# A change to a kernel

A Trainium2 kernel in raw Bass. Each change is traced through the code before it is run; then its result is given, and at the end why.

## The inputs

From the reference program:

~~~python
D_MODEL = 1024
BATCH = 1
SEQ = 128
DEPTH = 2
DEC_BATCH = 1
DEC_SEQ = 512
PAST_LEN = 128
GRID_W = 64
N_EVEN = (DEPTH + 1) // 2
N_ODD = DEPTH // 2
D_FF = 2816
N_MOD = 9
CHUNK = 128
Q_BLOCK = 128
ROPE_BASE = 10000.0
H_A = 4
DK_A = 64
DV_A = 128
H_B = 8
HS_B = 64
LORA_W = 64
LORA_A = 64
LORA_G = 128
H_C = 4
DH_C = 128
HQ_D = 8
HKV_D = 2
HD_D = 64
WA = H_A * DV_A
WB = H_B * HS_B
WC = H_C * DH_C
WD = HQ_D * HD_D
P_A = 2 * H_A * DK_A + 2 * WA
P_B = 3 * WB + LORA_W + LORA_A + LORA_G
P_C = 3 * WC + 4 * H_C + WC
P_D = WD + 2 * HKV_D * HD_D
kernel_name = 'hybrid_bidir_diffusion_step'
~~~

The reference program's inputs, by name, type and shape:

~~~text
x_prompt: float32 [1, 128, 1024]
x_sample: float32 [1, 512, 1024]
state_ret: float32 [1, 1, 2, 4, 64, 128]
state_rwkv: float32 [1, 1, 2, 8, 64, 64]
state_mlstm_c: float32 [1, 1, 2, 4, 128, 128]
state_mlstm_n: float32 [1, 1, 2, 4, 128]
state_mlstm_m: float32 [1, 1, 2, 4]
cache_k: float32 [1, 1, 2, 128, 64]
cache_v: float32 [1, 1, 2, 128, 64]
c: float32 [1, 1024]
c_ctx: float32 [1024]
ada_w: float32 [2, 1024, 9216]
ada_b: float32 [2, 9216]
norm_g: float32 [2, 3, 1024]
ffn_w1: float32 [2, 2, 1024, 5632]
ffn_w2: float32 [2, 2, 2816, 1024]
w_in_even: float32 [1, 1024, 3328]
w_out_even: float32 [1, 1024, 1024]
ret_log_decay: float32 [1, 2, 4]
ret_gn_w: float32 [1, 512]
rwkv_mu: float32 [1, 1792]
rwkv_w0: float32 [1, 2, 512]
rwkv_w2: float32 [1, 2, 64, 512]
rwkv_a0: float32 [1, 2, 512]
rwkv_a2: float32 [1, 2, 64, 512]
rwkv_g2: float32 [1, 128, 512]
rwkv_k_k: float32 [1, 512]
rwkv_k_a: float32 [1, 512]
rwkv_r_k: float32 [1, 8, 64]
rwkv_ln_w: float32 [1, 512]
rwkv_ln_b: float32 [1, 512]
w_in_odd: float32 [1, 1024, 2832]
w_out_odd: float32 [1, 1024, 1024]
mlstm_i_bias: float32 [1, 2, 4]
mlstm_f_bias: float32 [1, 2, 4]
mlstm_norm_w: float32 [1, 512]
attn_qk_norm: float32 [1, 2, 64]
final_norm: float32 [1024]
~~~

## The kernel

This version passes the check below. Parts that the changes do not touch are left out, as marked.

~~~python
from contextlib import ExitStack
import numpy as np
import concourse.bass as bass
from concourse import mybir
F32 = mybir.dt.float32
F32R = mybir.dt.float32r
ALU = mybir.AluOpType
ACT = mybir.ActivationFunctionType
AX = mybir.AxisListType
P = 128
D_MODEL, D_FF, N_MOD, DEPTH = 1024, 2816, 9, 2
SEQ, DEC_SEQ, PAST = 128, 512, 128
NT = SEQ + DEC_SEQ
NCH = NT // P
DB = D_MODEL // P
FB = D_FF // P
HALF_F = FB // 2
RING = 4
REST = 18560
SPLITS = 2
SETS = 4
EPS = 1e-6
GRID_W, ROPE_BASE = 64, 10000.0
HS = 64
LEVELS = 7
DECAY_MAX = float(np.exp(-0.5))
PROMPT = slice(0, SEQ)
SAMPLE = slice(SEQ, NT)
LEFT = slice(0, NT // 2)
RIGHT = slice(NT // 2, NT)
PROJECTIONS = ("ret", "rwkv", "mlstm", "att")
RET_BLOCKS, RWKV_BLOCKS = 12, 14
MLSTM_BLOCKS, ATT_BLOCKS = 18, 7
def const_layout():
    r = np.arange(P)
    row, col = r[:, None], r[None, :]
    parts = {
        "ident": (row == col),
        "ones": np.ones((P, P)),
        "ones64": (row // HS == col // HS),
        "mask_f": np.concatenate([row < col, row <= col], 1),
        "mask_b": np.concatenate([row > col, row >= col], 1),
    }
    lv = []
    for b in (1 << n for n in range(LEVELS)):
        same = row // (2 * b) == col // (2 * b)
        lv.append(same & (row % (2 * b) < b) & (col % (2 * b) >= b))
    parts["merge_f"] = np.concatenate(lv, 1)
    parts["merge_b"] = np.concatenate([m.T for m in lv], 1)
    perm = np.zeros((P, P))
    for m in range(P):
        if m % 32 < 16:
            perm[m + 16, m] = -1.0
        else:
            perm[m - 16, m] = 1.0
    parts["turn"] = perm
    nf = HS // 4
    inv = (np.float32(ROPE_BASE) ** (-np.arange(nf, dtype=np.float32) / np.float32(nf))).astype(np.float32)
    t = np.arange(DEC_SEQ)
    pos = np.where((r % HS < HS // 2)[:, None], (t // GRID_W)[None, :], (t % GRID_W)[None, :]).astype(np.float32)
    ang = pos * inv[r % nf][:, None]
    parts["cos"] = np.cos(ang)
    parts["sin"] = np.sin(ang)
    parts["ahead"] = np.maximum(col - row, 0)
    parts["behind"] = np.maximum(row - col, 0)
    parts["from1"] = np.broadcast_to(col + 1, (P, P))
    parts["to1"] = np.broadcast_to(P - col, (P, P))
    parts["left_f"] = (P - 1) - row
    parts["left_b"] = row
    parts["neg_f"] = np.where(row <= col, 0.0, -1e30)
    parts["neg_b"] = np.where(row >= col, 0.0, -1e30)
    at, cols = {}, 0
    for k, v in parts.items():
        at[k] = (cols, cols + v.shape[1])
        cols += v.shape[1]
    return at, np.concatenate([np.asarray(v, np.float32) for v in parts.values()], 1)
PARAM_COLS = [("norm_g", DEPTH * 3 * DB), ("final", DB), ("ada_b", DEPTH * N_MOD * DB), ("gn_w", 4), ("mu", 14),
# ... lines 78 to 80 left out
def param_layout():
    at, cols = {}, 0
    for k, n in PARAM_COLS:
        at[k] = (cols, cols + n)
        cols += n
    return at, cols
def stages_of_layer(layer):
    mixers = [("ret", RET_BLOCKS, DB), ("rwkv", RWKV_BLOCKS, DB)] if layer == 0 else \
             [("mlstm", MLSTM_BLOCKS, DB), ("att", ATT_BLOCKS, DB)]
    def ffn(j):
        return [(f"{what}{j}{half}", n, k) for half in "ab" for what, n, k in (("up", 2 * HALF_F, DB), ("down", DB, HALF_F))]
    return [("ada", N_MOD * DB, DB), ("norm0", 1, 0)] + ffn(0) + [("norm1", 1, 0)] + mixers + \
           [("out", DB, DB), ("norm2", 1, 0)] + ffn(1)
AFTER_MIXER = {"rwkv": 4, "out": 8, "att": 4}
def build(nc, w, x_in, consts_in, params_in, lora_in, st, outs, stop=None):
    cat, _ = const_layout()
    pat, npar = param_layout()
    tile0, blk0, free0, x0, tile_cols = {}, {}, {}, {}, []
    tiles = blks = xs = 0
    freed = {"dve": SETS, "act": SETS}
    for layer in range(DEPTH):
# ... lines 102 to 106 left out
                tiles += blocks
                tile_cols += [k * P] * blocks
            blks += 1 if name == "ada" else blocks
            xs += blocks if name == "out" or name.startswith("down") else 0
    blk0[DEPTH, "norm"], free0[DEPTH, "norm"], x0[DEPTH, "norm"] = blks, dict(freed), xs
    held = {tile0[0, "rwkv"], tile0[0, "out"], tile0[1, "att"], tile0[1, "out"]}
    with ExitStack() as ctx:
        def sb(name, shape):
            return ctx.enter_context(nc.sbuf_tensor(name, shape, F32))
        def rounded(name, shape):
            return ctx.enter_context(nc.sbuf_tensor(name, shape, F32R))
        def shared(name, floats):
            with nc.sbuf_tensor(name, [P, floats], F32) as t:
                return t
        def sem(name):
            return ctx.enter_context(nc.semaphore(name))
        cst = sb("cst", [P, max(b for _, b in cat.values())])
        par = sb("par", [P, npar])
        x = sb("x", [P, DB, NT])
        lora = sb("lora", [P, 3, 512])
        mod = sb("mod", [P, N_MOD * DB, 2])
        gs = sb("gs", [P, 3, DB, 2])
        scond = sb("scond", [P, DB, 2])
        rs = sb("rs", [P, NT])
        scond_hi = rounded("scond_hi", [P, DB, 2])
        scond_lo = rounded("scond_lo", [P, DB, 2])
        h_mem = shared("h_mem", 2 * DB * NT)
        h_hi = rounded("h_hi", [P, DB, NT])
        h_lo = rounded("h_lo", [P, DB, NT])
        y = h_mem[:, 0:DB * NT].rearrange("p (a b) -> p a b", a=DB)
        TILE = HALF_F * P
        w_mem = shared("w_mem", (RING + 2 * SPLITS) * TILE)
        ring = sb("ring", [P, RING, TILE])
        w_hi = rounded("w_hi", [P, SPLITS, TILE])
        w_lo = rounded("w_lo", [P, SPLITS, TILE])
        rest = shared("rest", REST)
        g_hi = rounded("g_hi", [P, HALF_F, NT])
# ... lines 144 to 148 left out
        ps = ctx.enter_context(nc.psum_tensor("ps", [P, 8 * 512], F32))
        def C(name, rows=P):
            a, b = cat[name]
            return cst[0:rows, a:b]
        def prm(name, i=0, n=1, rows=P):
            a, _ = pat[name]
            return par[0:rows, a + i:a + i + n]
        def over(ap, n):
            return ap.unsqueeze(2).to_broadcast([ap.shape[0], ap.shape[1], n])
        def each(ap, n):
            return ap.unsqueeze(1).to_broadcast([ap.shape[0], n, ap.shape[1]])
        def pair(s):
            at = 1024 * s + 512
            return ps[:, at - NT // 2:at], ps[:, at:at + NT // 2], ps[:, at - NT // 2:at + NT // 2]
        def bank(b, lo=0, hi=512):
            return ps[:, 512 * b + lo:512 * b + hi]
        def grid(ap, *dims):
            names = "abcde"[:len(dims)]
            return ap.rearrange(f"p ({' '.join(names)}) -> p {' '.join(names)}",
                                **{k: d for k, d in zip(names[1:], dims[1:])})
        class Area:
            def __init__(self, mem, at=0, end=None):
                self.mem, self.at, self.end = mem, at, mem.shape[1] if end is None else end
            def take(self, *dims):
                n = int(np.prod(dims))
                v = self.mem[:, self.at:self.at + n]
                self.at += n
                assert self.at <= self.end, self.at
                return grid(v, *dims) if len(dims) > 1 else v
        def chunk(c):
            return slice(c * P, (c + 1) * P)
        ORDER = ([0, 1, 2, 3, 4], [0, 4, 3, 2, 1])
        loaded = sem("loaded")
        land = [sem(f"land{r}") for r in range(RING)]
        high_ready = sem("high_ready")
        split_ready = sem("split_ready")
        tiles_done = sem("tiles_done")
        norm_ready = sem("norm_ready")
        free_dve = sem("free_dve")
        free_act = sem("free_act")
        silu_ready = sem("silu_ready")
        prod_ready = sem("prod_ready")
        g_high = sem("g_high")
        gated_ready = sem("gated_ready")
        mix_high = sem("mix_high")
        mix_split = sem("mix_split")
        cond_high = sem("cond_high")
        cond_ready = sem("cond_ready")
        mod_ready = sem("mod_ready")
        x_ready = sem("x_ready")
        sq_ready = sem("sq_ready")
        ms_ready = sem("ms_ready")
        root_ready = sem("root_ready")
        scaled = sem("scaled")
        h_high = sem("h_high")
# ... lines 204 to 212 left out
            def __init__(self, eng, s):
                self.eng, self.s, self.n = eng, s, 0
            def __call__(self, ins):
                self.n += 1
                ins.then_inc(self.s, 1)
                self.eng.wait_ge(self.s, self.n)
        def parts_first(eng, n):
            return range(n, n + SPLITS) if n in held or n == 0 else ()
        def high_part(act, n, i=0):
            r, cols = n % RING, tile_cols[n]
            act.wait_ge(land[r], i * 16 + 16 * (n // RING + 1))
            act.wait_ge(tiles_done, i * 4 + n + 1)
            act.activation(w_hi[:, n % SPLITS, 0:cols], ring[:, r, 0:cols], ACT.Copy).then_inc(high_ready, 1)
        def low_part(dve, n, i=0):
            r, cols = n % RING, tile_cols[n]
            dve.wait_ge(high_ready, i * 4 + n + 1)
            dve.tensor_tensor(w_lo[:, n % SPLITS, 0:cols], ring[:, r, 0:cols],
                              w_hi[:, n % SPLITS, 0:cols].bitcast(F32), ALU.subtract).then_inc(split_ready, 1)
        def stepped(eng, n0, n, part, body):
            def ahead(i, u):
                if n0 + u + SPLITS < tiles and not held & {n0 + u + 1, n0 + u + SPLITS}:
                    part(eng, n0 + u + SPLITS, i)
            m = (n - SPLITS) // 4
            if m > 1:
                with eng.Fori(0, m) as i:
                    for u in range(4):
                        body(i, u, lambda: part(eng, n0 + u + SPLITS, i))
            else:
                m = 0
            for t in range(4 * m, n):
                body(t // 4, t % 4, lambda: ahead(0, t))
        def looped(eng, n, body):
            if n // 4 > 1:
                with eng.Fori(0, n // 4) as i:
                    for u in range(4):
                        body(i, u)
            elif n // 4:
                for u in range(4):
                    body(0, u)
            for u in range(n % 4):
                body(n // 4, u)
        mx = Area(rest)
        mix = mx.take(DB, NT)
        def squares(name):
            return mix if name == "norm2" else y
# ... lines 258 to 264 left out
        hn_root = sem("hn_root")
        def tensor_head_norm(pe, q, src, table, tmp):
            for stage, go, done in ((src, None, hn_mean), (tmp, hn_sq, hn_var)):
                for b in range(4):
                    if go is not None:
                        pe.wait_ge(go, 4 * q + b + 1)
                    pr, sa, _ = pair(b)
                    pe.matmul(pr, table, stage[:, b, LEFT], start=True, stop=True)
                    pe.matmul(sa, table, stage[:, b, RIGHT], start=True, stop=True).then_inc(done, 1)
        def scalar_head_norm(act, q, src, tmp):
            for b in range(4):
                act.wait_ge(hn_cent, 4 * q + b + 1)
                act.activation(tmp[:, b, :], src[:, b, :], ACT.Square).then_inc(hn_sq, 1)
            for b in range(4):
                act.wait_ge(hn_ms, 4 * q + b + 1)
                act.activation(tmp[:, b, :], tmp[:, b, :], ACT.Sqrt).then_inc(hn_root, 1)
        def vector_head_norm(dve, turn, q, src, tmp, n, eps, weight):
            for b in range(4):
                dve.wait_ge(hn_mean, 4 * q + b + 1)
# ... lines 284 to 324 left out
        RT_UPD = [(d, i) for d in range(2) for i in range(NCH - 1)]
        def pool_retention(pool):
            pool.wait_ge(proj_ready, RET_BLOCKS)
            for d in range(2):
                pool.memset(rt_s[:, d, 0, :, :], 0.0).then_inc(rt_zero, 1)
                pool.dma_start(rt_s[:, d, ORDER[d][1], :, :], st["s_ret"][d]).then_inc(first, 16)
            for d in range(2):
                pool.wait_ge(rt_state, (NCH - 1) * d + 1)
                pool.dma_start(outs["ret"][d], rt_end[:, d, :, :]).then_inc(saved, 16)
# ... lines 334 to 362 left out
            def scores(c):
                if c >= 2:
                    pe.wait_ge(rt_weighed, c - 1)
                for hd in range(4):
                    lo, b = HS * (hd % 2), hd // 2
                    ins = pe.matmul(bank(4 * (c % 2) + hd % 2, b * P, b * P + P), rt_p[lo:lo + HS, 2 + b, chunk(c)],
                                    rt_p[lo:lo + HS, b, chunk(c)], start=True, stop=True)
                ins.then_inc(rt_score, 1)
# ... lines 371 to 393 left out
        def scalar_retention(act, turn):
            for d, table in ((0, rt_decay), (1, rt_back)):
# ... lines 396 to 401 left out
                act.activation(rt_kdec[:, 4 * d:4 * d + 4], prm("lg_head", 4 * d, 4), ACT.Exp,
                               scale=C(("left_f", "left_b")[d]))
            act.activation(rt_cdec[:, :], prm("lg_part", 0, 4), ACT.Exp, scale=float(P)).then_inc(rt_tab, 1)
            for c in range(NCH):
                act.wait_ge(rt_vt, c + 1)
                act.activation(rt_v[:, c, :], bank(4 + c % 2), ACT.Copy).then_inc(rt_v_ready, 1)
            act.activation(rt_p[:, 8:12, :], rt_p[:, 8:12, :], ACT.Silu).then_inc(rt_silu, 1)
            for c in range(NCH):
                act.wait_ge(rt_o, c + 1)
# ... lines 411 to 459 left out
        def rope(dve, turn, v, turned, tmp, go, count, done):
            dve.wait_ge(go, count)
            dve.tensor_tensor(tmp, turned, C("sin"), ALU.mult)
            turn(dve.tensor_tensor(v, v, C("cos"), ALU.mult))
            dve.tensor_tensor(v, v, tmp, ALU.add).then_inc(done, 1)
            dve.wait_ge(done, count)
# ... lines 466 to 534 left out
        RW_BATCHES = [(d, i) for i in range(NCH) for d in range(2)]
        NB = len(RW_BATCHES)
        def where(hd):
            b, odd = hd // 2, hd % 2
            return b, HS * odd, b // 2, 2 * odd + b % 2
        def pool_rwkv(pool):
            pool.wait_ge(proj_ready, RET_BLOCKS + RWKV_BLOCKS)
            for d in range(2):
                pool.memset(rw_s[:, d, :, :], 0.0).then_inc(rw_zero, 1)
            for d in range(2):
                pool.wait_ge(rw_s_ready, d + 1)
                pool.dma_start(outs["rwkv"][d], rw_s[:, d, :, :]).then_inc(saved, 16)
                pool.wait_ge(saved, 16 * (d + 3))
                pool.dma_start(rw_s[:, d, :, :], st["s_rwkv"][d]).then_inc(rw_first, 16)
# ... lines 549 to 723 left out
        def vector_rwkv(dve, turn):
# ... lines 725 to 737 left out
            for n, (d, i) in enumerate(RW_BATCHES):
# ... lines 739 to 790 left out
                    dve.tensor_tensor(rw_t[:, g, :, :], rw_t[:, g, :, :], each(C("ident"), 4), ALU.add)
                    dve.tensor_tensor(rw_tt[:, g, :, :], rw_tt[:, g, :, :], each(C("ident"), 4), ALU.add)\
# ... lines 793 to 807 left out
                S = rw_s[:, d, :, :]
# ... lines 809 to 863 left out
        R = HS
# ... lines 865 to 885 left out
        def run(d, c):
            lo, hi = c * P, (c + 1) * P
            return slice(lo, hi) if d == 0 else slice(hi - 1, lo - 1 if lo else None, -1)
        def pool_mlstm(pool):
            pool.wait_ge(proj_ready, RET_BLOCKS + RWKV_BLOCKS + MLSTM_BLOCKS)
            for d in range(2):
                pool.memset(ml_c[:, d, :, :], 0.0).then_inc(ml_zero, 1)
            pool.memset(ml_v[:, :, :, P:P + 1], 1.0).then_inc(ml_zero, 1)
            for d in range(2):
                pool.wait_ge(ml_done, d + 1)
                pool.dma_start(outs["mc"][d], ml_c[:, d, :, :]).then_inc(saved, 16)
                pool.wait_ge(saved, 16 * (5 + d))
                pool.dma_start(ml_c[:, d, :, :], st["s_mc"][d]).then_inc(ml_first, 16)
            for d in range(2):
                pool.dma_start(outs["m"][d], ml_mend[32 * d:32 * d + 4, :]).then_inc(saved, 16)
# ... lines 901 to 951 left out
        def scalar_mlstm(act, turn):
            act.activation(ml_p[:, 4:8, :], ml_p[:, 4:8, :], ACT.Copy, scale=float(P) ** -0.5).then_inc(ml_kscaled, 1)
            act.wait_ge(ml_fg, 1)
            t = ml_left[0:R, :]
# ... lines 956 to 958 left out
            for c in range(NCH):
                for j, (go, src) in enumerate(((ml_vt, ml_v[:, c, :, 0:P]), (ml_kt, ml_kn[:, c, :, :]))):
                    act.wait_ge(go, c + 1)
                    act.activation(src, grid(bank(2 * j + c % 2), 4, P), ACT.Copy).then_inc(ml_nat, 1)
            act.wait_ge(ml_rows, 1)
            for c in range(NCH):
# ... lines 965 to 973 left out
            for n in range(NB):
                act.wait_ge(ml_mm, n + 1)
                act.activation(ml_bd, grid(bank(3), 4, P), ACT.Copy).then_inc(ml_bd_ready, 1)
                act.wait_ge(ml_arg, n + 1)
                act.activation(ml_w[:, :, :], ml_w[:, :, :], ACT.Exp).then_inc(ml_w_ready, 1)
                act.wait_ge(ml_nd, n + 1)
                act.activation(ml_w[:, :, :], grid(bank(5), 4, P), ACT.Abs).then_inc(ml_abs, 1)
            act.activation(ml_p[:, 14:18, :], ml_p[:, 14:18, :], ACT.Sigmoid).then_inc(ml_sig, 1)
            scalar_head_norm(act, 2, mix[:, 0:4, :], ml_kn.rearrange("p a b c -> p (a b c)")
                             .rearrange("p (a b) -> p a b", a=4))
        def vector_mlstm(dve, turn):
            dve.wait_ge(proj_ready, RET_BLOCKS + RWKV_BLOCKS + MLSTM_BLOCKS)
            ig, fg = ml_p[0:R, 12, :], ml_p[0:R, 13, :]
            dve.tensor_scalar(fg, fg, prm("f_bias", rows=R), None, ALU.add).then_inc(ml_fg, 1)
            dve.tensor_scalar(ig, ig, prm("i_bias", rows=R), None, ALU.add)
            dve.memset(ml_b[0:R, :], 0.0)
# ... lines 990 to 1023 left out
            dve.tensor_tensor(grid(ml_left[0:R, :], NCH, P), grid(ig, NCH, P), over(ml_last[0:R, :], P),
                              ALU.subtract).then_inc(ml_rows, 1)
            dve.wait_ge(ml_g_ready, 1)
            dve.wait_ge(ml_zero, 3)
            for n, (d, i) in enumerate(RW_BATCHES):
# ... lines 1029 to 1041 left out
                dve.wait_ge(ml_w_ready, n + 1)
                dve.tensor_tensor(ml_sw[:, :, :], ml_w[:, :, :], grid(bank(0), 4, P), ALU.mult).then_inc(ml_fed, 1)
                dve.wait_ge(ml_fed, n + 1)
                dve.wait_ge(ml_nd, n + 1)
# ... lines 1046 to 1095 left out
        AT_UNITS = [(c, hd) for c in range(NCH) for hd in range(8)]
        NU = len(AT_UNITS)
        def key_pair(s):
            at = 1024 * s + 384
            return ps[:, at:at + P], ps[:, at + P:at + NT], ps[:, at:at + NT]
        def keys_of(c):
            return 1 if c == 0 else NCH
        def pool_attention(pool):
            pool.wait_ge(proj_ready, RET_BLOCKS + RWKV_BLOCKS + MLSTM_BLOCKS + ATT_BLOCKS)
            pool.dma_start(at_ck[:, :, :], st["s_ck"]).then_inc(at_cached, 16)
            pool.dma_start(grid(at_cv, 2, HS), st["s_cv"]).then_inc(at_cached, 16)
            pool.wait_ge(at_normed, 6)
            for g in range(2):
                pool.dma_start(outs["ck"][g], at_p[0:HS, 4 + g, PROMPT]).then_inc(saved, 16)
            pool.wait_ge(at_v_ready, 1)
            pool.dma_start(outs["cv"], at_v[:, 0, :]).then_inc(saved, 16)
# ... lines 1112 to 1130 left out
            def scores(n):
                c, hd = AT_UNITS[n]
                lo, g = HS * (hd % 2), hd // 4
                pr, sa, _ = key_pair(n % 2)
                q = at_p[lo:lo + HS, hd // 2, chunk(c)]
                if n >= 2:
                    pe.wait_ge(at_exp, n - 1)
                if c == 0:
                    pe.matmul(pr, q, at_p[lo:lo + HS, 4 + g, PROMPT], start=True, stop=True).then_inc(at_score, 1)
                else:
                    pe.matmul(pr, q, at_ck[lo:lo + HS, g, :], start=True, stop=True)
                    pe.matmul(sa, q, at_p[lo:lo + HS, 4 + g, SAMPLE], start=True, stop=True).then_inc(at_score, 1)
            def turned(n):
                c, hd = AT_UNITS[n]
                pe.wait_ge(at_prob, n + 1)
                if n >= 1:
                    pe.wait_ge(at_pt_ready, n)
                for j in range(keys_of(c)):
                    ins = pe.transpose(key_pair(2)[2][:, j * P:(j + 1) * P], at_e[:, n % 2, j * P:(j + 1) * P], C("ident"))
                ins.then_inc(at_pt, 1)
            def values(n):
                c, hd = AT_UNITS[n]
                lo, g = HS * (hd % 2), hd // 4
                pe.wait_ge(at_pt_ready, n + 1)
                if n >= 2:
                    pe.wait_ge(at_out, n - 1)
                nk = keys_of(c)
                for j in range(nk):
                    v = at_cv[:, g * HS:(g + 1) * HS] if c and j == 0 else at_v[:, j, g * HS:(g + 1) * HS]
                    ins = pe.matmul(bank(6 + n % 2, 0, P)[lo:lo + HS], v, at_t[:, n % 2, j * P:(j + 1) * P],
                                    start=(j == 0), stop=(j == nk - 1))
                ins.then_inc(at_o, 1)
# ... lines 1163 to 1169 left out
        def scalar_attention(act, turn):
# ... lines 1171 to 1173 left out
            act.activation(at_v[:, 0:4, :].rearrange("p a b -> p (a b)"), bank(6), ACT.Copy)
            act.activation(at_v[:, 4, :], bank(7, 0, P), ACT.Copy).then_inc(at_v_ready, 1)
            for b in range(6):
                act.wait_ge(at_ms, b + 1)
                act.activation(at_tmp[:, b, :], at_tmp[:, b, :], ACT.Sqrt).then_inc(at_root, 1)
            for n in range(NU + 2):
# ... lines 1180 to 1187 left out
                if 1 <= n <= NU:
# ... lines 1189 to 1191 left out
                    if n >= 3:
                        act.wait_ge(at_o, n - 2)
                    act.activation(at_t[:, (n - 1) % 2, 0:w], key_pair(2)[2][:, 0:w], ACT.Copy).then_inc(at_pt_ready, 1)
                if n >= 2:
                    c, hd = AT_UNITS[n - 2]
                    lo = HS * (hd % 2)
                    act.wait_ge(at_o, n - 1)
                    act.activation(mix[lo:lo + HS, 4 + hd // 2, chunk(c)], bank(6 + n % 2, 0, P)[lo:lo + HS],
                                   ACT.Copy).then_inc(at_out, 1)
        def vector_attention(dve, turn):
            for b in range(6):
# ... lines 1203 to 1229 left out
            dve.wait_ge(at_out, NU)
            dve.wait_ge(saved, 16 * 11)
            dve.sem_inc(mix_ready, 4)
        block = ctx.enter_context(nc.Block())
        @block.sync
        def _(sp):
            sp.dma_start(cst[:, :], consts_in).then_inc(loaded, 16)
            sp.dma_start(par[:, :], params_in).then_inc(loaded, 16)
            sp.dma_start(lora[:, :, :], lora_in).then_inc(loaded, 16)
            sp.dma_start(x[:, :, :], x_in).then_inc(loaded, 16)
            def stream(src, n0, n, cols):
                def one(i, u):
                    at = src[i * RING + u]
                    sp.wait_ge(split_ready, i * RING + n0 + u + 1)
                    r = (n0 + u) % RING
                    sp.dma_start(ring[:, r, 0:cols], at).then_inc(land[r], 16)
                looped(sp, n, one)
            for layer in range(DEPTH):
                for name, blocks, k in stages_of_layer(layer):
                    if tile0[layer, name] in held and k:
                        sp.wait_ge(mix_ready, 4 * (1 + (name == "out")) + 8 * layer)
                        if name != "out":
                            sp.wait_ge(saved, 16 * (2 if layer == 0 else 8))
                    if k:
                        stream(w[layer][name], tile0[layer, name], blocks, k * P)
            sp.wait_ge(y_ready, DB)
            sp.dma_start(outs["y"], y).then_inc(stored, 16)
            sp.wait_ge(stored, 16)
        @block.tensor
        def _(pe):
            pe.wait_ge(loaded, 64)
            pe.sem_inc(tiles_done, SPLITS)
            def pairs_read(layer, name):
                pe.wait_ge(free_dve, free0[layer, name]["dve"])
                pe.wait_ge(free_act, free0[layer, name]["act"])
            def linear(layer, name, n, k_blocks, hi, lo, last_k=None):
                b0, n0 = blk0[layer, name], tile0[layer, name]
                pairs_read(layer, name)
                reader, f0 = (free_act, free0[layer, name]["act"]) if name in PROJECTIONS else \
                             (free_dve, free0[layer, name]["dve"])
                def one(i, u):
                    left, right, _ = pair((b0 + u) % SETS)
                    s = (n0 + u) % SPLITS
                    pe.wait_ge(reader, i * 4 + f0 + u + 1 - SETS)
                    pe.wait_ge(split_ready, i * 4 + RING + n0 + u + 1)
                    for k in range(k_blocks):
                        if last_k is not None and k == k_blocks - 1:
                            pe.wait_ge(gated_ready, last_k)
                        w_h, w_l = w_hi[:, s, k * P:(k + 1) * P], w_lo[:, s, k * P:(k + 1) * P]
                        first, last = k == 0, k == k_blocks - 1
                        for weights, acts in ((w_h, hi), (w_h, lo), (w_l, hi)):
                            start, stop = first and weights is w_h and acts is hi, last and weights is w_l
                            pe.matmul(left, weights, acts[:, k, LEFT], start=start, stop=stop)
                            mm = pe.matmul(right, weights, acts[:, k, RIGHT], start=start, stop=stop)
                    mm.then_inc(tiles_done, 1)
                looped(pe, n, one)
            def ada(layer):
                b0, n0 = blk0[layer, "ada"], tile0[layer, "ada"]
                pe.wait_ge(cond_ready, 2)
                pairs_read(layer, "ada")
                at = grid(bank(2 * (b0 % SETS)), 256, 2)
                def one(i, u):
                    s = (n0 + u) % SPLITS
                    pe.wait_ge(split_ready, i * 4 + RING + n0 + u + 1)
                    for k in range(DB):
                        for j, (weights, acts) in enumerate(((w_hi, scond_hi), (w_hi, scond_lo), (w_lo, scond_hi))):
                            mm = pe.matmul(at[:, i * 4 + u, :], weights[:, s, k * P:(k + 1) * P], acts[:, k, :],
                                           start=(k == 0 and j == 0), stop=(k == DB - 1 and j == 2))
                    mm.then_inc(tiles_done, 1)
                looped(pe, N_MOD * DB, one)
            norms = [0]
            def norm(layer, name):
                left, right, _ = pair(blk0[layer, name] % SETS)
                pairs_read(layer, name)
                for k in range(DB):
                    pe.wait_ge(sq_ready, norms[0] * DB + k + 1)
                    pe.matmul(left, C("ones"), squares(name)[:, k, LEFT], start=(k == 0), stop=(k == DB - 1))
                    mm = pe.matmul(right, C("ones"), squares(name)[:, k, RIGHT], start=(k == 0), stop=(k == DB - 1))
                mm.then_inc(norm_ready, 1)
                norms[0] += 1
            halves = 0
# ... lines 1311 to 1332 left out
                        pe.wait_ge(mix_split, DB * (layer + 1))
                        linear(layer, "out", DB, DB, h_hi, h_lo)
            norm(DEPTH, "norm")
        @block.scalar
        def _(act):
            turn = Order(act, act_chain)
            act.wait_ge(loaded, 64)
            turn(act.activation(scond[:, :, :], grid(prm("cond", 0, 2 * DB), DB, 2), ACT.Silu))
            act.activation(scond_hi[:, :, :], scond[:, :, :], ACT.Copy).then_inc(cond_high, 1)
            act.sem_inc(free_act, SETS)
            norms, fblocks, projected = [0], [0], [0]
            def parts(layer, name):
                for n in parts_first(act, tile0[layer, name]):
                    high_part(act, n)
            def only_parts(layer, name, n):
                n0 = tile0[layer, name]
                parts(layer, name)
                def one(i, u, split_ahead):
                    act.wait_ge(tiles_done, i * 4 + SPLITS + n0 + u + 1)
                    split_ahead()
                stepped(act, n0, n, high_part, one)
            def norm(layer, name, shift):
                q = norms[0]
                for k in range(DB):
                    if q:
                        act.wait_ge(x_ready, x0[layer, name] - DB + k + 1)
                    act.activation(squares(name)[:, k, :], x[:, k, :], ACT.Square).then_inc(sq_ready, 1)
                act.wait_ge(ms_ready, q + 1)
                act.activation(rs[:, :], rs[:, :], ACT.Sqrt).then_inc(root_ready, 1)
                if shift is not None:
                    for k in range(DB):
                        act.wait_ge(scaled, DB * q + k + 1)
                        act.activation(h_hi[:, k, PROMPT], normed[:, k % 2, PROMPT], ACT.Identity,
                                       bias=mod[:, shift * DB + k, 0:1])
                        act.activation(h_hi[:, k, SAMPLE], normed[:, k % 2, SAMPLE], ACT.Identity,
                                       bias=mod[:, shift * DB + k, 1:2]).then_inc(h_high, 1)
                norms[0] += 1
            def up(layer, name):
                b0, n0, g0 = blk0[layer, name], tile0[layer, name], fblocks[0]
                def one(i, u, split_ahead):
                    act.wait_ge(tiles_done, i * 4 + SPLITS + n0 + u + 1)
                    split_ahead()
                    f = u // 2
                    if u % 2 == 0:
                        act.activation(silu[:, f % 2, :], pair((b0 + u) % SETS)[2], ACT.Silu).then_inc(silu_ready, 1)
                    else:
                        act.wait_ge(prod_ready, i * 2 + g0 + f + 1)
                        act.activation(g_hi[:, i * 2 + f, :], prod[:, f % 2, :], ACT.Copy).then_inc(g_high, 1)
                stepped(act, n0, 2 * HALF_F, high_part, one)
                fblocks[0] += HALF_F
            def project(layer, name, n, dst):
                b0, n0, p0 = blk0[layer, name], tile0[layer, name], projected[0]
                parts(layer, name)
                def one(i, u, split_ahead):
                    act.wait_ge(tiles_done, i * 4 + SPLITS + n0 + u + 1)
                    split_ahead()
                    act.activation(dst[:, i * 4 + u, :], pair((b0 + u) % SETS)[2], ACT.Copy)\
                       .then_inc(proj_ready, 1)
                    act.wait_ge(proj_ready, i * 4 + p0 + u + 1)
                    act.sem_inc(free_act, 1)
                stepped(act, n0, n, high_part, one)
                projected[0] += n
            for layer in range(DEPTH):
                only_parts(layer, "ada", N_MOD * DB)
                act.wait_ge(mod_ready, layer + 1)
                for j in range(3):
                    norm(layer, f"norm{j}", 3 * j)
                    if j != 1:
                        for half in "ab":
                            up(layer, f"up{j // 2}{half}")
# ... lines 1403 to 1419 left out
                    for k in range(DB):
                        act.activation(h_hi[:, k, :], mix[:, k, :], ACT.Copy).then_inc(mix_high, 1)
                    only_parts(layer, "out", DB)
            norm(DEPTH, "norm", None)
        @block.vector
        def _(dve):
            turn = Order(dve, dve_chain)
            dve.wait_ge(cond_high, 1)
            dve.tensor_tensor(scond_lo[:, :, :], scond[:, :, :], scond_hi[:, :, :].bitcast(F32), ALU.subtract)\
               .then_inc(cond_ready, 2)
            dve.sem_inc(free_dve, SETS)
            dve.sem_inc(gated_ready, 2)
            dve.sem_inc(split_ready, RING)
            norms, fblocks = [0], [0]
            def parts(layer, name):
                for n in parts_first(dve, tile0[layer, name]):
                    low_part(dve, n)
            def only_parts(layer, name, n, then=None):
                parts(layer, name)
                def one(i, u, split_ahead):
                    split_ahead()
                    if then is not None:
                        then(i, u)
                stepped(dve, tile0[layer, name], n, low_part, one)
            def modulation(layer):
                only_parts(layer, "ada", N_MOD * DB)
                dve.wait_ge(tiles_done, SPLITS + tile0[layer, "ada"] + N_MOD * DB)
                src = grid(bank(2 * (blk0[layer, "ada"] % SETS), 0, 2 * N_MOD * DB), N_MOD * DB, 2)
                turn(dve.tensor_tensor(mod[:, :, :], src, over(prm("ada_b", layer * N_MOD * DB, N_MOD * DB), 2),
                                       ALU.add))
                dve.sem_inc(free_dve, 1)
                for g in (2, 8):
                    m = mod[:, g * DB:(g + 1) * DB, :]
                    turn(dve.tensor_scalar(m, m, 0.5, None, ALU.mult))
                for j in range(3):
                    last = dve.scalar_tensor_tensor(out=gs[:, j, :, :], in0=mod[:, (3 * j + 1) * DB:(3 * j + 2) * DB, :],
                                                    scalar=1.0, in1=over(prm("norm_g", (3 * layer + j) * DB, DB), 2),
                                                    op0=ALU.add, op1=ALU.mult)
                turn(last)
                dve.sem_inc(mod_ready, 1)
            def norm(layer, name, j):
                q = norms[0]
                dve.wait_ge(norm_ready, q + 1)
                dve.tensor_scalar(rs[:, :], pair(blk0[layer, name] % SETS)[2], 1.0 / D_MODEL, EPS, ALU.mult, ALU.add)\
                   .then_inc(ms_ready, 1)
                dve.wait_ge(root_ready, q + 1)
                dve.sem_inc(free_dve, 1)
                turn(dve.reciprocal(rs[:, :], rs[:, :]))
                def low(k):
                    dve.wait_ge(h_high, DB * q + k + 1)
                    for part, cond in ((PROMPT, 0), (SAMPLE, 1)):
                        shift = mod[:, 3 * j * DB + k, cond:cond + 1]
                        ins = dve.scalar_tensor_tensor(out=h_lo[:, k, part], in0=normed[:, k % 2, part], scalar=shift,
                                                       in1=h_hi[:, k, part].bitcast(F32),
                                                       op0=ALU.add, op1=ALU.subtract)
                    ins.then_inc(h_ready, 1)
                for k in range(DB):
                    if j is None:
                        dve.scalar_tensor_tensor(out=y[:, k, :], in0=x[:, k, :], scalar=prm("final", k),
                                                 in1=rs[:, :], op0=ALU.mult, op1=ALU.mult).then_inc(y_ready, 1)
                        continue
                    if k >= 2:
                        dve.wait_ge(h_ready, DB * q + k - 1)
                    for part, cond in ((PROMPT, 0), (SAMPLE, 1)):
                        ins = dve.scalar_tensor_tensor(out=normed[:, k % 2, part], in0=x[:, k, part],
                                                       scalar=gs[:, j, k, cond:cond + 1], in1=rs[:, part],
                                                       op0=ALU.mult, op1=ALU.mult)
                    ins.then_inc(scaled, 1)
                    if k:
                        low(k - 1)
                if j is not None:
                    low(DB - 1)
                norms[0] += 1
            def up(layer, name):
                b0, n0, g0 = blk0[layer, name], tile0[layer, name], fblocks[0]
                def one(i, u, split_ahead):
                    dve.wait_ge(tiles_done, i * 4 + SPLITS + n0 + u + 1)
                    split_ahead()
                    f = u // 2
                    if u % 2:
                        dve.wait_ge(silu_ready, i * 2 + g0 + f + 1)
                        dve.wait_ge(gated_ready, i * 2 + g0 + f + 1)
                        dve.tensor_tensor(prod[:, f % 2, :], silu[:, f % 2, :], pair((b0 + u) % SETS)[2], ALU.mult)\
                           .then_inc(prod_ready, 1)
                        dve.wait_ge(g_high, i * 2 + g0 + f + 1)
                        dve.sem_inc(free_dve, 2)
                        dve.tensor_tensor(g_lo[:, i * 2 + f, :], prod[:, f % 2, :],
                                          g_hi[:, i * 2 + f, :].bitcast(F32), ALU.subtract).then_inc(gated_ready, 1)
                stepped(dve, n0, 2 * HALF_F, low_part, one)
                fblocks[0] += HALF_F
            def residual(layer, name, gate):
                b0, n0, xn = blk0[layer, name], tile0[layer, name], x0[layer, name]
                parts(layer, name)
                def one(i, u, split_ahead):
                    dve.wait_ge(tiles_done, i * 4 + SPLITS + n0 + u + 1)
                    split_ahead()
                    src = pair((b0 + u) % SETS)[2]
                    for part, cond in ((PROMPT, 0), (SAMPLE, 1)):
                        xb = x[:, i * 4 + u, part]
                        ins = dve.scalar_tensor_tensor(out=xb, in0=src[:, part],
                                                       scalar=mod[:, i * 4 + (gate * DB + u), cond:cond + 1],
                                                       in1=xb, op0=ALU.mult, op1=ALU.add)
                    ins.then_inc(x_ready, 1)
                    dve.wait_ge(x_ready, i * 4 + xn + u + 1)
                    dve.sem_inc(free_dve, 1)
# ... lines 1525 to 1546 left out
                        dve.tensor_tensor(h_lo[:, k, :], mix[:, k, :], h_hi[:, k, :].bitcast(F32), ALU.subtract)\
                           .then_inc(mix_split, 1)
                    residual(layer, "out", 5)
            norm(DEPTH, "norm", None)
        @block.gpsimd
        def _(pool):
            pool_retention(pool)
            pool_rwkv(pool)
            pool_mlstm(pool)
            pool_attention(pool)
            pool.wait_ge(saved, 16 * 11)
def _tiles(a, k):
    r, c = a.shape
    t = a.reshape(r // (k * P), k, P, c // P, P).transpose(3, 0, 2, 1, 4)
    return np.ascontiguousarray(t.reshape(-1, P, k * P))
def _cols(v):
    return np.ascontiguousarray(v).reshape(-1, P).T
def kernel(**inputs):
# ... lines 1565 to 1568 left out
    arrays = {}
    tok = np.concatenate([v["x_prompt"][0], v["x_sample"][0]], 0)
    arrays["x_in"] = np.ascontiguousarray(tok.T.reshape(DB, P, NT).transpose(1, 0, 2))
    at, table = const_layout()
    arrays["consts"] = table
    for layer in range(DEPTH):
        arrays[f"w{layer}_ada"] = _tiles(v["ada_w"][layer], DB)
        for j in range(2):
            w1 = v["ffn_w1"][layer, j].reshape(D_MODEL, 2, FB, P).transpose(0, 2, 1, 3).reshape(D_MODEL, -1)
            for half in range(2):
                cols = slice(half * 2 * HALF_F * P, (half + 1) * 2 * HALF_F * P)
                arrays[f"w{layer}_up{j}{'ab'[half]}"] = _tiles(w1[:, cols], DB)
            for half in range(2):
# ... lines 1582 to 1596 left out
    par = np.zeros((P, npar), f)
    def put(name, a):
        par[:a.shape[0], pat[name][0]:pat[name][0] + a.shape[1]] = a
    def rows(a):
        r = np.zeros((P, 1), f)
        r[0:4, 0], r[32:36, 0] = a[0], a[1]
        return r
# ... lines 1604 to 1608 left out
    put("q_gain", np.tile(v["attn_qk_norm"][0, 0], 2)[:, None])
    put("k_gain", np.tile(v["attn_qk_norm"][0, 1], 2)[:, None])
    lg = v["ret_log_decay"][0]
    put("lg_head", np.tile(lg.reshape(1, 8), (P, 1)))
# ... lines 1613 to 1616 left out
    cond = np.stack([v["c_ctx"], v["c"][0]], 1)
    put("cond", cond.reshape(DB, P, 2).transpose(1, 0, 2).reshape(P, 2 * DB))
    arrays["params"] = par
    lora = np.zeros((P, 3, 512), f)
# ... lines 1621 to 1632 left out
    arrays = {k: np.ascontiguousarray(a) for k, a in arrays.items()}
    ap = {k: nc.dram_tensor(k, a.shape, F32, kind="ExternalInput").ap() for k, a in arrays.items()}
    shapes = {"y": (P, DB, NT), "ret": (2, P, 2, P), "rwkv": (2, P, 4, HS), "mc": (2, P, 4, P + 1),
              "m": (2, 4, 1), "ck": (2, HS, P), "cv": (P, P)}
    outs = {k: nc.dram_tensor(f"out_{k}", s, F32, kind="ExternalOutput").ap() for k, s in shapes.items()}
# ... lines 1638 to 1643 left out
    rwkv = r["out_rwkv"].transpose(0, 2, 1, 3).reshape(2, 8, HS, HS).transpose(0, 1, 3, 2)[None, None]
# ... lines 1645 to 1648 left out
    return tuple(np.ascontiguousarray(a) for a in out)
~~~

## The check

Each version is built for the chip and then run in the instruction-level simulator with its race detector on. The run must end, and the outputs must be finite and agree with the reference within bounds. A version can fail by a data race, a semaphore race, a deadlock, NaN or inf, wrong values, a read of memory that it has not written, or a refusal by the build. The simulator fills memory that was never written with NaN and refuses most reads of bytes that still belong to an earlier tile.

## Change 1, to the kernel above

~~~diff
--- before.py
+++ after.py
@@ -110,6 +110,7 @@
             xs += blocks if name == "out" or name.startswith("down") else 0
     blk0[DEPTH, "norm"], free0[DEPTH, "norm"], x0[DEPTH, "norm"] = blks, dict(freed), xs
     held = {tile0[0, "rwkv"], tile0[0, "out"], tile0[1, "att"], tile0[1, "out"]}
+    held |= {tile0[layer, name] for layer in range(DEPTH) for name in ("ada", "up0a")}
     with ExitStack() as ctx:
         def sb(name, shape):
             return ctx.enter_context(nc.sbuf_tensor(name, shape, F32))
@@ -128,12 +129,11 @@
         gs = sb("gs", [P, 3, DB, 2])
         scond = sb("scond", [P, DB, 2])
         rs = sb("rs", [P, NT])
-        scond_hi = rounded("scond_hi", [P, DB, 2])
-        scond_lo = rounded("scond_lo", [P, DB, 2])
         h_mem = shared("h_mem", 2 * DB * NT)
         h_hi = rounded("h_hi", [P, DB, NT])
         h_lo = rounded("h_lo", [P, DB, NT])
         y = h_mem[:, 0:DB * NT].rearrange("p (a b) -> p a b", a=DB)
+        ada_row = h_mem[0:2, 0:N_MOD * D_MODEL]
         TILE = HALF_F * P
         w_mem = shared("w_mem", (RING + 2 * SPLITS) * TILE)
         ring = sb("ring", [P, RING, TILE])
@@ -178,6 +178,7 @@
         def chunk(c):
             return slice(c * P, (c + 1) * P)
         ORDER = ([0, 1, 2, 3, 4], [0, 4, 3, 2, 1])
+        par_loaded = sem("par_loaded")
         loaded = sem("loaded")
         land = [sem(f"land{r}") for r in range(RING)]
         high_ready = sem("high_ready")
@@ -192,8 +193,9 @@
         gated_ready = sem("gated_ready")
         mix_high = sem("mix_high")
         mix_split = sem("mix_split")
-        cond_high = sem("cond_high")
         cond_ready = sem("cond_ready")
+        ada_row_ready = sem("ada_row_ready")
+        ada_turned = sem("ada_turned")
         mod_ready = sem("mod_ready")
         x_ready = sem("x_ready")
         sq_ready = sem("sq_ready")
@@ -217,7 +219,7 @@
                 ins.then_inc(self.s, 1)
                 self.eng.wait_ge(self.s, self.n)
         def parts_first(eng, n):
-            return range(n, n + SPLITS) if n in held or n == 0 else ()
+            return range(n, n + SPLITS) if n in held else ()
         def high_part(act, n, i=0):
             r, cols = n % RING, tile_cols[n]
             act.wait_ge(land[r], i * 16 + 16 * (n // RING + 1))
@@ -1233,10 +1235,7 @@
         block = ctx.enter_context(nc.Block())
         @block.sync
         def _(sp):
-            sp.dma_start(cst[:, :], consts_in).then_inc(loaded, 16)
-            sp.dma_start(par[:, :], params_in).then_inc(loaded, 16)
-            sp.dma_start(lora[:, :, :], lora_in).then_inc(loaded, 16)
-            sp.dma_start(x[:, :, :], x_in).then_inc(loaded, 16)
+            sp.dma_start(par[:, :], params_in).then_inc(par_loaded, 16)
             def stream(src, n0, n, cols):
                 def one(i, u):
                     at = src[i * RING + u]
@@ -1246,7 +1245,7 @@
                 looped(sp, n, one)
             for layer in range(DEPTH):
                 for name, blocks, k in stages_of_layer(layer):
-                    if tile0[layer, name] in held and k:
+                    if name in ("rwkv", "att", "out"):
                         sp.wait_ge(mix_ready, 4 * (1 + (name == "out")) + 8 * layer)
                         if name != "out":
                             sp.wait_ge(saved, 16 * (2 if layer == 0 else 8))
@@ -1257,7 +1256,6 @@
             sp.wait_ge(stored, 16)
         @block.tensor
         def _(pe):
-            pe.wait_ge(loaded, 64)
             pe.sem_inc(tiles_done, SPLITS)
             def pairs_read(layer, name):
                 pe.wait_ge(free_dve, free0[layer, name]["dve"])
@@ -1284,19 +1282,27 @@
                     mm.then_inc(tiles_done, 1)
                 looped(pe, n, one)
             def ada(layer):
-                b0, n0 = blk0[layer, "ada"], tile0[layer, "ada"]
-                pe.wait_ge(cond_ready, 2)
+                n0 = tile0[layer, "ada"]
                 pairs_read(layer, "ada")
-                at = grid(bank(2 * (b0 % SETS)), 256, 2)
-                def one(i, u):
-                    s = (n0 + u) % SPLITS
-                    pe.wait_ge(split_ready, i * 4 + RING + n0 + u + 1)
+                pe.wait_ge(cond_ready, 1)
+                def group(i, u):
+                    pe.wait_ge(ada_row_ready, i * 4 + N_MOD * layer + u + 1)
                     for k in range(DB):
-                        for j, (weights, acts) in enumerate(((w_hi, scond_hi), (w_hi, scond_lo), (w_lo, scond_hi))):
-                            mm = pe.matmul(at[:, i * 4 + u, :], weights[:, s, k * P:(k + 1) * P], acts[:, k, :],
-                                           start=(k == 0 and j == 0), stop=(k == DB - 1 and j == 2))
-                    mm.then_inc(tiles_done, 1)
-                looped(pe, N_MOD * DB, one)
+                        n = n0 + u * DB + k
+                        r = n % RING
+                        pe.wait_ge(land[r], i * (4 * DB // RING * 16) + 16 * (n // RING + 1))
+                        for half in range(2):
+                            at = u % 2 * D_MODEL + half * 512
+                            mm = pe.matmul(ps[0:2, at:at + 512], scond[:, k, :],
+                                           ring[:, r, half * 512:(half + 1) * 512],
+                                           start=(k == 0), stop=(k == DB - 1))
+                        mm.then_inc(tiles_done, 1)
+                looped(pe, N_MOD, group)
+                pe.wait_ge(ada_row_ready, N_MOD * (layer + 1) + 2)
+                pe.wait_ge(loaded, 48)
+                for b in range(N_MOD * DB):
+                    ins = pe.transpose(bank(4, 2 * b, 2 * b + 2), ada_row[:, b * P:(b + 1) * P], C("ident", 2)[:, 0:2])
+                ins.then_inc(ada_turned, 1)
             norms = [0]
             def norm(layer, name):
                 left, right, _ = pair(blk0[layer, name] % SETS)
@@ -1336,9 +1342,9 @@
         @block.scalar
         def _(act):
             turn = Order(act, act_chain)
-            act.wait_ge(loaded, 64)
-            turn(act.activation(scond[:, :, :], grid(prm("cond", 0, 2 * DB), DB, 2), ACT.Silu))
-            act.activation(scond_hi[:, :, :], scond[:, :, :], ACT.Copy).then_inc(cond_high, 1)
+            act.wait_ge(par_loaded, 16)
+            act.activation(scond[:, :, :], grid(prm("cond", 0, 2 * DB), DB, 2), ACT.Silu).then_inc(cond_ready, 1)
+            act.sem_inc(ada_row_ready, 2)
             act.sem_inc(free_act, SETS)
             norms, fblocks, projected = [0], [0], [0]
             def parts(layer, name):
@@ -1351,6 +1357,16 @@
                     act.wait_ge(tiles_done, i * 4 + SPLITS + n0 + u + 1)
                     split_ahead()
                 stepped(act, n0, n, high_part, one)
+            def ada(layer):
+                n0 = tile0[layer, "ada"]
+                def row(i, u):
+                    act.wait_ge(tiles_done, i * 4 * DB + SPLITS + n0 + (u + 1) * DB)
+                    act.activation(ada_row[:, bass.ds(i * 4 * D_MODEL + u * D_MODEL, D_MODEL)],
+                                   ps[0:2, u % 2 * D_MODEL:(u % 2 + 1) * D_MODEL], ACT.Copy)\
+                       .then_inc(ada_row_ready, 1)
+                looped(act, N_MOD, row)
+                act.sem_inc(high_ready, N_MOD * DB)
+                parts(layer, "up0a")
             def norm(layer, name, shift):
                 q = norms[0]
                 for k in range(DB):
@@ -1393,7 +1409,8 @@
                 stepped(act, n0, n, high_part, one)
                 projected[0] += n
             for layer in range(DEPTH):
-                only_parts(layer, "ada", N_MOD * DB)
+                ada(layer)
+                act.wait_ge(loaded, 48)
                 act.wait_ge(mod_ready, layer + 1)
                 for j in range(3):
                     norm(layer, f"norm{j}", 3 * j)
@@ -1424,9 +1441,6 @@
         @block.vector
         def _(dve):
             turn = Order(dve, dve_chain)
-            dve.wait_ge(cond_high, 1)
-            dve.tensor_tensor(scond_lo[:, :, :], scond[:, :, :], scond_hi[:, :, :].bitcast(F32), ALU.subtract)\
-               .then_inc(cond_ready, 2)
             dve.sem_inc(free_dve, SETS)
             dve.sem_inc(gated_ready, 2)
             dve.sem_inc(split_ready, RING)
@@ -1442,9 +1456,15 @@
                         then(i, u)
                 stepped(dve, tile0[layer, name], n, low_part, one)
             def modulation(layer):
-                only_parts(layer, "ada", N_MOD * DB)
-                dve.wait_ge(tiles_done, SPLITS + tile0[layer, "ada"] + N_MOD * DB)
-                src = grid(bank(2 * (blk0[layer, "ada"] % SETS), 0, 2 * N_MOD * DB), N_MOD * DB, 2)
+                def free(i, u):
+                    dve.wait_ge(tiles_done, i * 4 + SPLITS + tile0[layer, "ada"] + u + 1)
+                    dve.sem_inc(split_ready, 1)
+                looped(dve, N_MOD * DB, free)
+                parts(layer, "up0a")
+                dve.wait_ge(ada_turned, layer + 1)
+                dve.wait_ge(par_loaded, 16)
+                dve.wait_ge(loaded, 48)
+                src = grid(bank(4, 0, 2 * N_MOD * DB), N_MOD * DB, 2)
                 turn(dve.tensor_tensor(mod[:, :, :], src, over(prm("ada_b", layer * N_MOD * DB, N_MOD * DB), 2),
                                        ALU.add))
                 dve.sem_inc(free_dve, 1)
@@ -1550,6 +1570,9 @@
             norm(DEPTH, "norm", None)
         @block.gpsimd
         def _(pool):
+            pool.dma_start(cst[:, :], consts_in).then_inc(loaded, 16)
+            pool.dma_start(x[:, :, :], x_in).then_inc(loaded, 16)
+            pool.dma_start(lora[:, :, :], lora_in).then_inc(loaded, 16)
             pool_retention(pool)
             pool_rwkv(pool)
             pool_mlstm(pool)
@@ -1572,7 +1595,8 @@
     at, table = const_layout()
     arrays["consts"] = table
     for layer in range(DEPTH):
-        arrays[f"w{layer}_ada"] = _tiles(v["ada_w"][layer], DB)
+        arrays[f"w{layer}_ada"] = np.ascontiguousarray(
+            v["ada_w"][layer].reshape(DB, P, N_MOD, D_MODEL).transpose(2, 0, 1, 3).reshape(-1, P, D_MODEL))
         for j in range(2):
             w1 = v["ffn_w1"][layer, j].reshape(D_MODEL, 2, FB, P).transpose(0, 2, 1, 3).reshape(D_MODEL, -1)
             for half in range(2):
~~~

### Trace

1. Hunks in order.
 - `held` gains tile0 of "ada" and "up0a" for both layers.
 - `scond_hi`/`scond_lo` go; `ada_row = h_mem[0:2, 0:9216]` appears.
 - New semaphores are `par_loaded`, `ada_row_ready` and `ada_turned`; `cond_high` goes.
 - `parts_first` drops `n == 0`.
 - SP loads only `par`; its mixer gate is now chosen by name.
 - PE drops `loaded` 64. `ada` becomes fp32 row matmuls into banks 0-3, then 72 transposes into bank 4.
 - ACT gets `ada` (rows, `high_ready` += 72, parts of up0a).
 - DVE drops the cond split; `modulation` gets the `free` loop on `split_ready` and reads bank 4.
 - Pool issues cst, x and lora on `loaded`.
 - The host lays out w_ada as [72, 128, 1024].

2. Host layout and result index. The reshape to (8,128,9,1024) followed by transpose (2,0,1,3) makes tile g*8+k hold rows k*128.. and columns g*1024... PE uses `n = n0 + u * DB + k` with i adding 32 tiles, so group g consumes tiles 8g..8g+7. `scond[:, k, :]` is [128, 2] and the moving half is [128, 512], so the output is [2, 512] in one bank. Row g lands at columns g*1024. Transpose b puts `ada_row[:, 128b:128b+128]` at bank 4 columns 2b, 2b+1, and `grid(bank(4, 0, 144), 72, 2)` reads [p, b, cond], the order that `ada_b` and `mod` use. Values agree.

3. Bounds and shapes. h_mem is 2*8*640 = 10240 floats against 9216. `looped(9)` is Fori(0,2) with u 0..3, then i=2, u=0. The ds starts are 0..7168 in the loop and 8192 last, ending at 9216. The bank parity `u % 2` holds across i because 4i is even. The transpose has in [2,128], identity [2,2] and out [128,2], all fp32. An fp32 moving operand of 512 columns and an output of one bank are what the Trainium skill's TensorE page allows.

4. Are ring slots loaded before PE reads them? PE waits `land[r]` for `i * 128 + 16 * (n // 4 + 1)`. For tile 0 that is 16. Tile 37 (i=1, u=0, k=5; printed n is 5, r=1) waits 128+32 = 160, and 37//4+1 = 10 loads of slot 1 make 160. Tile 71 (i=2, k=7) waits 256+32 = 288 = 16*18. Layer 1 only adds n0. Each load of a slot waits for the preceding use, so increments of two loads never mix.

5. Can SP overwrite a tile that PE is reading? The load of tile n waits `split_ready` n+1. It begins at 4, and DVE adds one after `tiles_done >= 2 + n0 + tile + 1`. Tile 4 needs 5, thus tile 0 finished. PE increments on the second half's matmul, and matmuls complete in program order, so both halves are read. Tile 71 needs 72, thus 68 tiles (0..67) done. Tile 72 needs tile 68 done. No overwrite.

6. `ada_row_ready` starts at 2. Group 0 waits 1, group 1 waits 2, group 2 waits 3 (row 0 copied out of banks 0,1), group 8 waits 9 (row 6 copied). The final wait is 11 (all nine rows). Layer 1 group 0 waits 10 with 11 present; group 2 waits 12, after its own row 0; the end waits 20. ACT row g waits `tiles_done` of 2+n0+8(g+1). While ACT reads banks 0,1, PE writes 2,3. The copy covers 1024 columns, which both halves wrote. No bank collision here.

7. PSUM around the phase. `pairs_read(layer, "ada")` requires every earlier DVE and ACT reader, bank 4 included, by the unchanged counts. Afterwards norm0 calls `pairs_read`, and `free_dve` for ada is raised only after the `turn` on the bank 4 read. ACT's reads of banks 0-3 finished before PE passed its wait for 11. The table filling free0 is partly omitted, but the one increment for ada is unchanged by the diff. Each transpose may clear has_written bits in bank 4; nothing accumulates there, and data stays.

8. Does `ada_row` collide with h_hi, h_lo or y, which share its bytes? Layer 0: the first write follows group 0, and the next user is ACT's Square into y in norm0, after `act.wait_ge(mod_ready, layer + 1)`. That value follows `ada_turned`, so PE has read every row. Layer 1: row 0 waits for n0+10 in `tiles_done`, after all of up1b and down1b. The up matmuls were the readers of h_hi/h_lo, and DVE's reads of h_hi came before `h_ready`. The overlap is ordered both ways.

9. Split bookkeeping. Could `high_ready` drift? In layer 0, ACT adds 72 and then does `high_part` 72 and 73, making 73 and 74. DVE's `low_part` waits for exactly those. `split_ready` is 4+72, then 77 and 78, and PE's tile 72 waits 77. The `high_part` of 72 waits `tiles_done` 73 and that of 73 waits 74, which is 2+72. In layer 1 a sequencer increment might overtake an unfinished high_part, but row waits need PE to have consumed all earlier tiles, which needed their splits. The DVE `free` loop is covered by the same `tiles_done` wait.

10. Are any parts done twice or skipped? The stage before layer 1 ada has `ahead` at t=n-2 with n0+t+2 held and at t=n-1 with n0+t+1 held, so neither ada tile is split. The Fori part stays inside its stage: m=(n-2)//4 gives a top tile of at most n-1. ada no longer calls `parts`. up0a is split by the explicit `parts(layer, "up0a")` on both engines, and `up` does not call it. up's own steps then make tiles n0+2 onward. The SP gate by name selects rwkv, out, att, out: the former four.

11. Loads. par is waited on by ACT (16) before `scond` and by DVE before `ada_b`. cst, x and lora make 48, and only the full total is waited for, so their order is irrelevant. PE waits 48 before the identity, ACT before norm0, DVE before `ada_b`. PE reads `scond` after `cond_ready` 1, raised by the activation itself. Dropping `turn` there leaves Order's own count consistent. An unseen line waiting for `loaded` 64 cannot be excluded, but every printed one is changed.

12. Deadlock tour. DVE's `free` loop needs PE tiles. PE needs land, `cond_ready`, both initial free counts (4 from each engine, issued before any loop) and rows from ACT, which need only PE tiles. SP needs DVE's frees. Transposes need Pool's DMAs, issued first on its queue. ACT's up0a parts need land of 72 and 73, released by frees of 68 and 69. No cycle appears.

13. Forecast: no printed line yields a fault. The riskiest access is the layer 1 write of `ada_row` over h_hi/h_lo and its reuse as y; the `tiles_done` wait in `row` closes the first side and `act.wait_ge(mod_ready, layer + 1)` the second. Remaining doubt lies in omitted users of removed names and in the builder's handling of the dynamic slice of `ada_row`.

Verdict before the run: it passes the check (chance of passing: 86 in 100).

### Result

The version passed the check.

## Why change 1 passed

A near version deadlocked:

~~~text
DeadlockException: Deadlock detected!
simulate(): machine quiescent with 38 timeline(s) still parked — deadlock:
  Core 0: DVE waits for PE, PE waits for SP, SP waits for DVE.
  The program has branches, so an instruction said to be still to come may never run.
  Core 0: DVE is stuck at I-15666 (EventSemaphore): tiles_done (Sem108) is 2 and must be >= 3. PE I-1221 (Matmult, kern
~~~

From that version to this one:

~~~diff
--- before.py
+++ after.py
@@ -1246,5 +1246,5 @@
             for layer in range(DEPTH):
                 for name, blocks, k in stages_of_layer(layer):
-                    if tile0[layer, name] in held and k:
+                    if name in ("rwkv", "att", "out"):
                         sp.wait_ge(mix_ready, 4 * (1 + (name == "out")) + 8 * layer)
                         if name != "out":
~~~

The easiest break is a side effect of `held |= {tile0[layer, name] for layer in range(DEPTH) for name in ("ada", "up0a")}`. The set controls split lookahead and, in the near version, also the SP gate `if tile0[layer, name] in held and k:`.

There, layer 0 "ada" (tile 0, k = DB) meets `sp.wait_ge(mix_ready, 4 * (1 + (name == "out")) + 8 * layer)`, a wait for 4, and then a wait for `saved` 32, before any weight tile is streamed. The mixers that raise these run later and need those weights.

The message fits this cycle. `tiles_done` is 2, which is only PE's initial `pe.sem_inc(tiles_done, SPLITS)`. DVE's first trip of `free` needs 0 + 2 + 0 + 0 + 1 = 3. PE, likely at its `land[0]` wait for 16, waits for SP, and SP, likely at `mix_ready`, waits for DVE.

The passing line `if name in ("rwkv", "att", "out"):` restricts the gate to the four stages that directly follow a mixer, so ada and up0a stream without it.

The rule comes from the code and message: a wait must not stand before the load on which its own increments depend.

The trace in hindsight. The forecast was right. Step 10 decided it: "The SP gate by name selects rwkv, out, att, out" is exactly the property the near version lacks. Step 12 then closed the cycle from DVE's frees through SP and PE, though without naming the gate as its danger. The recount agrees for tile 37 (160), tile 71 (288), the row waits 9, 11, 12 and 20, and the split counts 73, 74, 77 and 78. Step 7 leaned on the omitted filling of `free0`, and steps 11 and 13 left open unseen `loaded` waits and uses of removed names. The pass settles these, and the dynamic slice of `ada_row`, for the build and simulator only; no chip run is shown.

To carry over. When a change adds members to a set that several engines test for different purposes, evaluate each test for every new member, and check that no wait it switches on stands before a load on which that wait's increments depend.
